# A change to a kernel

A Trainium2 kernel in Tile. Each change is traced through the code before it is run; then its result is given, and at the end why.

## The inputs

From the reference program:

~~~python
D_MODEL = 2048
BATCH = 1
SEQ = 256
DEPTH = 1
N_META = 16
POOL_WIDTH = D_MODEL
POOL_WINDOWS = (2, 4, 8, 16)
N_POOL_GROUPS = len(POOL_WINDOWS)
POOL_GROUP = POOL_WIDTH // N_POOL_GROUPS
CONV_WIDTH = D_MODEL
CONV_K = 3
N_BRANCHES = 2
FFN_HIDDEN = ((8 * D_MODEL // 3 + 255) // 256) * 256
IN_PROJ_WIDTH = POOL_WIDTH + 3 * CONV_WIDTH + N_BRANCHES * D_MODEL
EPS = 1e-6
kernel_name = "hybrid_pool_shortconv_gated_block"
_drawn_inputs = setup_inputs
def setup_inputs(seed: int = 0) -> dict:
    key = jax.random.key(seed)
    ks = jax.random.split(key, 16)
    f32 = jnp.float32
    nrm = lambda k, shape, scale: jax.random.normal(k, shape, f32) * scale
    return {
        "x": nrm(ks[0], (BATCH, SEQ, D_MODEL), 1.0),
        "meta_tokens": nrm(ks[1], (N_META, D_MODEL), 1.0),
        "norm_mix_g": 1.0 + nrm(ks[2], (D_MODEL,), 0.02),
        "w_in": nrm(ks[3], (D_MODEL, IN_PROJ_WIDTH), D_MODEL ** -0.5),
        "b_gate": nrm(ks[4], (N_BRANCHES * D_MODEL,), 0.02),
        "pool_w": nrm(ks[5], (N_POOL_GROUPS, POOL_GROUP, POOL_GROUP), POOL_GROUP ** -0.5),
        "pool_scale": 1.0 + nrm(ks[6], (POOL_WIDTH,), 0.02),
        "conv_w": nrm(ks[7], (CONV_K, CONV_WIDTH), CONV_K ** -0.5),
        "conv_out_w": nrm(ks[8], (CONV_WIDTH, D_MODEL), CONV_WIDTH ** -0.5),
        "w_o": nrm(ks[9], (D_MODEL, D_MODEL), D_MODEL ** -0.5),
        "norm_ffn_g": 1.0 + nrm(ks[10], (D_MODEL,), 0.02),
        "w_gate_up": nrm(ks[11], (D_MODEL, 2 * FFN_HIDDEN), D_MODEL ** -0.5),
        "w_down": nrm(ks[12], (FFN_HIDDEN, D_MODEL), FFN_HIDDEN ** -0.5),
        "norm_final_g": 1.0 + nrm(ks[13], (D_MODEL,), 0.02),
    }
def setup_inputs(seed=0):
    import zlib
    import numpy as np
    out = dict(_drawn_inputs(seed))
    spreads = {}
    factors = {'norm_mix_g': 2.862,
     'b_gate': 8.0,
     'pool_scale': 26.689,
     'norm_ffn_g': 14.405,
     'norm_final_g': 7.683}
    for name, (base, spread) in spreads.items():
        noise = np.random.default_rng([zlib.crc32(name.encode()), seed]).standard_normal(out[name].shape)
        drawn = base * np.exp(spread * noise) if base else spread * noise
        out[name] = __import__('jax').numpy.asarray(drawn.astype(out[name].dtype))
    for name, factor in factors.items():
        out[name] = (out[name] * factor).astype(out[name].dtype)
    return out
~~~

## The kernel

This version passes the check below. Lines that stand in the diff are not repeated here, as marked.

~~~python
from contextlib import ExitStack
import concourse.bass as bass
import concourse.tile as tile
from concourse import mybir
from concourse._compat import with_exitstack
from concourse.masks import make_identity
F32 = mybir.dt.float32
F32R = mybir.dt.float32r
AF = mybir.ActivationFunctionType
ALU = mybir.AluOpType
PSUM = bass.MemoryType.PSUM
P = 128
D = 2048
KT = D // P
NMETA = 16
SEQ = 256
T = NMETA + SEQ
HALO = 2
NH = SEQ + HALO
WINDOWS = (2, 4, 8, 16)
GT = KT // len(WINDOWS)
FF = 5632
FT = FF // P
EPS = 1e-6
CH = 8
HEAD = CH // 2
RAWS = 5
RING = 3
BW = 4
BC = BW * P
NC = D // BC
NB = SEQ // P
FC = FF // BC
# ... lines 34 to 40 stand in the diff
def block_kernel(ctx: ExitStack, tc: tile.TileContext, xT, xn, gfin, consts, spread, weights, out):
    nc = tc.nc
    one = ctx.enter_context(tc.tile_pool(name="one", bufs=1))
    apool = ctx.enter_context(tc.tile_pool(name="apool", bufs=1))
    wraw = ctx.enter_context(tc.tile_pool(name="wraw", bufs=RAWS))
    whi = ctx.enter_context(tc.tile_pool(name="whi", bufs=RING))
# ... lines 47 to 53 stand in the diff
    cst = one.tile([P, CPAD], F32, name="cst")
    xall = one.tile([P, KT, T], F32, name="xall", tag="stream")
    ones = one.tile([P, P], F32, name="ones")
    ident = one.tile([P, P], F32, name="ident")
    nc.scalar.dma_start(out=cst[:, :NCONST], in_=consts)
    nc.vector.memset(ones, 1.0)
    def col(base, j):
        return cst[:, base + j : base + j + 1]
    state = {"tile": 0, "loaded": 0, "cut": 0, "ready": 0, "bank": 0}
    def bank(tag=None):
        if tag is None:
            tag = "qc"[state["bank"] % 2]
            state["bank"] += 1
        return ps.tile([P, 512], F32, name="acc", tag=tag, bufs=4)
    def ring(name, n=SEQ):
        return tmp.tile([P, n], F32, name=name, tag="ring", bufs=10)
    def keep(name, slot):
        return tmp.tile([P, NH], F32, name=name, tag=f"keep{slot}")
    dummy = bank()
    for _ in range(WARM):
        nc.tensor.matmul(out=dummy[:, :P], lhsT=ones, rhs=ones, start=True, stop=True)
    make_identity(nc, ident)
    raws = {}
    n_chunks = weights.shape[0]
    def load(c, eng=None, parts=1):
        raw = wraw.tile([P, CH * P], F32, name="raw")
        step = CH * P // parts
        for s in range(0, CH * P, step):
# ... lines 82 to 94 stand in the diff
    def split_weights(j, parts=1):
        kind, c = jobs[j]
        if kind == 1:
            raw = raws.pop(c)
            hi, lo = part(j)
            step = CH * P // parts
            for s in range(0, CH * P, step):
                q = slice(s, s + step)
                cut(hi[:, q], lo[:, q], raw[:, q])
            splits[j] = hi, lo
        else:
            r0, r1_ = raws.pop(c), raws.pop(c + 1)
            b12, b11, b22, b21 = r0[:, :BC], r0[:, BC:], r1_[:, :BC], r1_[:, BC:]
            ta = sums.tile([P, 2 * BC], F32, name="ta")
            td = sums.tile([P, 2 * BC], F32, name="td")
            (ah, al), (bh, bl), (ch, cl), (dh, dl) = [part(j) for _ in range(4)]
            nc.vector.tensor_tensor(out=ta[:, :BC], in0=b11, in1=b12, op=ALU.add)
            cut(bh[:, :BC], bl[:, :BC], b11)
            nc.vector.tensor_tensor(out=ta[:, BC:], in0=b12, in1=b22, op=ALU.add)
            nc.vector.tensor_tensor(out=td[:, :BC], in0=ta[:, :BC], in1=b22, op=ALU.add)
            nc.vector.tensor_tensor(out=td[:, BC:], in0=td[:, :BC], in1=b21, op=ALU.add)
            cut(ah, al, ta)
            cut(dh, dl, td)
            cut(ch, cl, r1_)
            splits[j] = {"b11": (bh[:, :BC], bl[:, :BC]),
                         "t1": (ah[:, :BC], al[:, :BC]), "t3": (ah[:, BC:], al[:, BC:]),
                         "t2": (dh[:, :BC], dl[:, :BC]), "t4": (dh[:, BC:], dl[:, BC:]),
                         "b22": (ch[:, :BC], cl[:, :BC]), "b21": (ch[:, BC:], cl[:, BC:])}
        state["ready"] = j + 1
        state["cut"] = c + (1 if kind == 1 else 2)
    def advance(j):
        held_tiles[:] = [h for h in held_tiles if h[0] >= j]
        splits.pop(j - 1, None)
        while True:
            while state["loaded"] < min(state["cut"] + RAWS, n_chunks):
# ... lines 130 to 136 stand in the diff
        c, i = divmod(state["tile"], CH)
        if i == 0:
            advance(c)
        state["tile"] += 1
        hi, lo = splits[c]
        return hi[:, i * P : (i + 1) * P], lo[:, i * P : (i + 1) * P]
    def next_block():
        c, i = divmod(state["tile"], CH)
        assert i % BW == 0
        if i == 0:
            advance(c)
        state["tile"] += BW
        hi, lo = splits[c]
        return hi[:, i * P : (i + BW) * P], lo[:, i * P : (i + BW) * P]
    def mm_rows(p, a, b, block, first, last):
        hi, lo = block
        t = slice(a.shape[-1] - SEQ + b * P, a.shape[-1] - SEQ + (b + 1) * P)
        nc.tensor.matmul(out=p, lhsT=a[:, 0, t], rhs=hi, start=first, stop=False)
        nc.tensor.matmul(out=p, lhsT=a[:, 0, t], rhs=lo, start=False, stop=False)
        nc.tensor.matmul(out=p, lhsT=a[:, 1, t], rhs=hi, start=False, stop=last)
    def rows(acts):
        ps_ = [bank() for _ in range(NB)]
        for k, a in enumerate(acts):
            blk = next_block()
            for b in range(NB):
                mm_rows(ps_[b], a, b, blk, k == 0, k == len(acts) - 1)
        return ps_
    def mm_pair(p, a, off, first, last):
        hi, lo = next_tile()
        nc.tensor.matmul(out=p, lhsT=hi, rhs=a[:, :, off : off + SEQ], start=first, stop=False)
        nc.tensor.matmul(out=p[:, :SEQ], lhsT=lo, rhs=a[:, 0, off : off + SEQ], start=False, stop=last)
    def mm_flat(p, a, off, n, first, last):
        hi, lo = next_tile()
        p = p[:, :n]
        nc.tensor.matmul(out=p, lhsT=hi, rhs=a[:, 0, off : off + n], start=first, stop=False)
        nc.tensor.matmul(out=p, lhsT=hi, rhs=a[:, 1, off : off + n], start=False, stop=False)
        nc.tensor.matmul(out=p, lhsT=lo, rhs=a[:, 0, off : off + n], start=False, stop=last)
    def pair(rhs, off=0):
        p = bank()
        for i, a in enumerate(rhs):
            mm_pair(p, a, off, i == 0, i == len(rhs) - 1)
        return p
    def flat(rhs, off, n):
        p = bank()
        for i, a in enumerate(rhs):
            mm_flat(p, a, off, n, i == 0, i == len(rhs) - 1)
        return p
    def join(p):
        b = ring("b")
        nc.scalar.copy(out=b, in_=p[:, SEQ : 2 * SEQ])
        t = ring("t")
        nc.vector.tensor_tensor(out=t, in0=p[:, :SEQ], in1=b, op=ALU.add)
        return t
    def binary(o, a, b, op=ALU.mult):
        nc.vector.tensor_tensor(out=o, in0=a, in1=b, op=op)
        return o
    def split(dst, src, scale=None):
        n = src.shape[-1]
        hi, lo = dst[:, 0, :n], dst[:, 1, :n]
        if scale is None:
            nc.scalar.copy(out=hi, in_=src)
            nc.vector.tensor_tensor(out=lo, in0=src, in1=hi, op=ALU.subtract)
        else:
# ... lines 200 to 211 stand in the diff
    def turn(src, make, tag=None):
        for j in range(0, BW, 2):
            p = bank(tag)
            for i in range(2):
                for b in range(NB):
# ... lines 217 to 244 stand in the diff
            nc.scalar.activation(out=acc, in_=src, func=AF.Square)
            return
        sq = ring("sq", src.shape[-1])
        nc.scalar.activation(out=sq, in_=src, func=AF.Square)
        binary(acc, acc, sq, ALU.add)
    def rsqrt(r, ms, sd, y, y2, m2):
        nc.scalar.activation(out=sd, in_=ms, func=AF.Sqrt)
        nc.vector.reciprocal(out=y, in_=sd)
        nc.vector.tensor_tensor(out=y2, in0=y, in1=y, op=ALU.mult)
        nc.vector.scalar_tensor_tensor(out=m2, in0=ms, scalar=-0.5, in1=y2, op0=ALU.mult, op1=ALU.mult)
        nc.vector.scalar_tensor_tensor(out=r, in0=m2, scalar=1.5, in1=y, op0=ALU.add, op1=ALU.mult)
    def mean(o, p):
        nc.vector.tensor_scalar(out=o, in0=p, scalar1=1.0 / D, scalar2=EPS, op0=ALU.mult, op1=ALU.add)
    def rstd(acc, n, name):
        tot = bank()
# ... lines 260 to 270 stand in the diff
    for c in range(KT * HEAD // CH):
        k0 = c * CH // HEAD
        k1 = k0 + CH // HEAD
        parts = 2 if c == 0 else 1
        if c == 0:
            for k in range(k0, k1):
                nc.sync.dma_start(out=xall[:, k : k + 1, :], in_=xT[:, k : k + 1, :])
        else:
            nc.sync.dma_start(out=xall[:, k0:k1, :], in_=xT[:, k0:k1, :])
        load(c, nc.scalar if c == 0 else None, parts)
        state["loaded"] = c + 1
    for c in range(KT * HEAD // CH):
        k0 = c * CH // HEAD
        k1 = k0 + CH // HEAD
        xsp += [wide(xall[:, k, :], col(C_GMIX, k)) for k in range(k0, k1)]
        held_tiles.clear()
        split_weights(c, 2 if c == 0 else 1)
        for k in range(k0, k1):
            for m in range(HEAD):
                cc, i = divmod(state["tile"], CH)
                state["tile"] += 1
                hi, lo = splits[cc]
                hi, lo = hi[:, i * P : (i + 1) * P], lo[:, i * P : (i + 1) * P]
                p, a, f, last = heads[m][:, : SEQ + w0], xsp[k], NMETA - w0, k == KT - 1
                nc.tensor.matmul(out=p, lhsT=hi, rhs=a[:, 0, f:], start=k == 0, stop=False)
                nc.tensor.matmul(out=p, lhsT=hi, rhs=a[:, 1, f:], start=False, stop=False)
                nc.tensor.matmul(out=p, lhsT=lo, rhs=a[:, 0, f:], start=False, stop=last)
    acc1 = square_sum(T, "acc1")
    for k in range(KT):
        add_square(acc1, xall[:, k, :], k == 0)
    pooled = []
    def pool(j, p, r):
        w = WINDOWS[j // GT]
        n = SEQ + w
        u = binary(ring("u", n), p[:, :n], r[:, T - n :])
        s, lo, d = u, 0, 1
        while d < w:
            nxt = ring("win", n)
            nc.vector.tensor_tensor(out=nxt[:, lo + d :], in0=s[:, lo + d :], in1=s[:, lo : n - d], op=ALU.add)
            s, lo, d = nxt, lo + d, 2 * d
        pl = ring("pl")
        nc.vector.scalar_tensor_tensor(out=pl, in0=s[:, w:], scalar=1.0 / w, in1=u[:, w:],
                                       op0=ALU.mult, op1=ALU.subtract)
        pooled.append(narrow(pl, "a"))
    w = WINDOWS[HEAD // GT]
    p = flat(xsp, NMETA - w, SEQ + w)
    r1 = rstd(acc1, T, "r1")
    for j in range(HEAD):
        pool(j, heads[j], r1)
    pool(HEAD, p, r1)
# ... lines 321 to 332 stand in the diff
            o = ring("c1") if i == 1 else keep("cv", 1)[:, :SEQ]
# ... lines 334 to 349 stand in the diff
        def make(m, p):
# ... lines 351 to 402 stand in the diff
        j = state["job"]
        advance(j)
        state["job"] += 1
        return splits[j]
    def mm3(p, a, w, first, last):
        (ah, al), (wh, wl) = a, w
# ... lines 409 to 415 stand in the diff
        banks = {**plain, **prods}
        count = {k: 0 for k in banks}
        n_s = sum(s for _, s in plan)
        total = {k: n_s for k in prods}
        total.update({k: 2 * (len(plan) - n_s) + (n_s if k != "22" else -2 * held) for k in plain})
        def add(key, a, w):
            count[key] += 1
            mm3(banks[key], a, w, count[key] == 1, count[key] == total[key])
        def plain_step(f, k, w, keys):
            for key in keys:
                b, c = int(key[0]), int(key[1]) - 1
                add(key, f[f"a{b}{k + 1}"], [x[:, c * BC : (c + 1) * BC] for x in w])
        extra, kept = None, []
        for i, (m, s) in enumerate(plan):
            if m in late:
                late.pop(m)()
            if s:
                w = take()
                for key, a, b in UNIT:
                    add(key, forms[m][a], w[b])
            else:
                for k in range(2):
                    w = take()
                    if i < len(plan) - held:
                        plain_step(forms[m], k, w, ("11", "12", "21", "22"))
# ... lines 441 to 447 stand in the diff
                binary(e["12"], prods["p5"], e["12"], ALU.subtract)
# ... lines 449 to 457 stand in the diff
        for key in plain:
            b, cb = int(key[0]) - 1, 2 * g + int(key[1]) - 1
            h = hn[:, b, cb * BC : (cb + 1) * BC]
            binary(h, h, e[key], ALU.add)
        for key in plain:
            b, cb = int(key[0]) - 1, 2 * g + int(key[1]) - 1
            h = hn[:, b, cb * BC : (cb + 1) * BC]
            binary(h, plain[key], h, ALU.add)
            junk = tmr.tile([P, BC], F32, name="junk", tag="row", bufs=2)
            nc.scalar.activation(out=junk, in_=h, func=AF.Square, accum_out=sq2[:, b, cb : cb + 1])
        if g == 0:
            for b in range(NB):
                ms, s, sd = [st2[:, b, i : i + 1] for i in range(3)]
                binary(ms, sq2[:, b, 0:1], sq2[:, b, 1:2], ALU.add)
                mean(sd, ms)
                nc.scalar.activation(out=sd, in_=sd, func=AF.Sqrt)
                nc.vector.reciprocal(out=s, in_=sd)
    h_rows_of(2)
    h_rows_of(NC - 1)
    for b in range(NB):
        ms, s, sd, rest, r, y, y2, m2, sq = [st2[:, b, i : i + 1] for i in range(9)]
        binary(ms, ms, sq2[:, b, 2:3], ALU.add)
        binary(ms, ms, sq2[:, b, 3:4], ALU.add)
        mean(ms, ms)
        rsqrt(r, ms, sq, y, y2, m2)
        binary(rest, s, sd)
        nc.vector.tensor_scalar(out=rest, in0=rest, scalar1=-1.0, scalar2=2.0, op0=ALU.mult, op1=ALU.add)
        binary(rest, rest, sd)
        binary(rest, rest, r)
    a_rows = {}
    def turn_a(c, af, m0):
        def make(m, p):
            af[m0 + m] = pair_forms(p, lambda shape: slot(next(order), shape, F32R), m0 + m < 2)
        order = af["order"]
        turn(a_rows.pop(c), make, "q")
    def gate_up(c, late):
        plain, e, _, _ = group(hf, late)
        rest = [st2[:, b, 3:4] for b in range(NB)]
        out_ = []
        for b in range(NB):
            g, u = e[f"{b + 1}1"], e[f"{b + 1}2"]
            binary(g, plain[f"{b + 1}1"], g, ALU.add)
            sg = tmr.tile([P, BC], F32, name="sg", tag="row", bufs=2)
            nc.scalar.activation(out=sg, in_=g, func=AF.Sigmoid, scale=rest[b])
            binary(u, plain[f"{b + 1}2"], u, ALU.add)
            nc.vector.scalar_tensor_tensor(out=g, in0=g, scalar=rest[b], in1=sg, op0=ALU.mult, op1=ALU.mult)
            nc.vector.scalar_tensor_tensor(out=g, in0=u, scalar=rest[b], in1=g, op0=ALU.mult, op1=ALU.mult)
            out_.append(g)
        a_rows[c] = out_
    c = 0
    tail = {}
    for ci, n in enumerate(CHUNKS):
        af = {"order": iter(["a"] * slots["a"])}
        for i in range(n):
            late = {}
            if c == 0:
                late[KT // 2 - 4] = lambda: turn_h(NC - 2, "q")
                late[KT // 2 - 2] = lambda: turn_h(NC - 1, "q")
            elif i > 0:
                late[KT // 2 - 3] = lambda c=c, i=i: turn_a(c - 1, af, 2 * (i - 1))
            gate_up(c, late)
# ... lines 519 to 530 stand in the diff
        def square(b, i, q):
            nc.scalar.activation(out=junk[:, : q.stop - q.start], in_=hn[:, b, q], func=AF.Square,
                                 accum_out=sq[:, b, i : i + 1])
# ... lines 534 to 540 stand in the diff
                binary(base, sq[:, b, 0:1], part_, ALU.add)
                mean(base, base)
            elif i > 1:
                nc.vector.scalar_tensor_tensor(out=base if i < NC else ms, in0=part_, scalar=1.0 / D, in1=base,
                                               op0=ALU.mult, op1=ALU.add)
        def finish(b, between=lambda: None):
            ms, sd, y, y2, m2, r = [st[:, b, i : i + 1] for i in range(1, 7)]
# ... lines 548 to 554 stand in the diff
                    nc.vector.tensor_scalar(out=o, in0=o, scalar1=r, scalar2=None, op0=ALU.mult)
                (nc.sync if n_ < 2 else nc.scalar).dma_start(
                    out=out[b * P : (b + 1) * P, n_ * BC : (n_ + 1) * BC], in_=o)
        for g in range(NC // 2):
            late = {2 * n - 2: lambda: turn_a(c - 1, af, 2 * (n - 1))} if g == 0 else {}
            ends = last and g == NC // 2 - 1
            plain, e, kept, step = group(af, late, HELD if ends else 0)
            keys = [f"{b + 1}{i + 1}" for b in range(NB) for i in range(2)]
            for key in keys:
                b, cb = int(key[0]) - 1, 2 * g + int(key[1]) - 1
                h = hn[:, b, cb * BC : (cb + 1) * BC]
                binary(h, h, e[key], ALU.add)
            for key in keys:
                b, cb = int(key[0]) - 1, 2 * g + int(key[1]) - 1
                h = hn[:, b, cb * BC : (cb + 1) * BC]
                if ends and key == "22":
                    binary(h, plain[key], h, ALU.add)
                    lots = [slice(i * BC // 2, (i + 1) * BC // 2) for i in range(2)]
                    where = [slice(cb * BC + q.start, cb * BC + q.stop) for q in lots]
                    for i, q in enumerate(lots):
                        p = bank("q")[:, : BC // 2]
                        for n_, (f, k, w) in enumerate(kept):
                            mm3(p, f[f"a2{k + 1}"], [x[:, BC + q.start : BC + q.stop] for x in w], n_ == 0,
                                n_ == len(kept) - 1)
                        binary(h[:, q], p, h[:, q], ALU.add)
                        square(b, cb + i, where[i])
                    weigh(b, where[0])
                    gather(b, cb)
                    gather(b, cb + 1)
                    finish(b, lambda: weigh(b, where[1]))
                    continue
                for f, k, w in kept:
                    step(f, k, w, (key,))
                binary(h, plain[key], h, ALU.add)
                if last:
                    i, q = NC if cb == NC - 1 else cb, slice(cb * BC, (cb + 1) * BC)
                    square(b, i, q)
                    weigh(b, q)
                    gather(b, i)
                    if i == NC:
                        finish(b)
# ... lines 596 to 603 stand in the diff
def tiles_of(w):
    import numpy as np
    k, m = w.shape
    return np.asarray(w).reshape(k // P, P, m // P, P).transpose(2, 0, 1, 3)
def plan_of(n, at):
# ... lines 609 to 614 stand in the diff
    for n in CHUNKS:
        for i in range(n):
            at = (0, 3) if c + i == 0 else (1, 4) if (n - i) % 2 else (0, 3, 6)
            yield "up", c + i, 0, plan_of(KT // 2, at)
        for g in range(NC // 2):
            yield "down", c, g, plan_of(2 * n, (0,) if c + n == FC and g == 1 else (0, 3))
        c += n
def job_list(n_chunks):
    tail = [s for *_, plan in groups() for _, s in plan]
    c = n_chunks - 2 * len(tail)
    jobs = [(1, i) for i in range(c)]
    for s in tail:
        jobs += [(4, c)] if s else [(1, c), (1, c + 1)]
        c += 2
    return jobs
def by_rows(t):
    m, k = t.shape[:2]
    return t.reshape(m // BW, BW, k, P, P).transpose(0, 2, 1, 3, 4)
def stream_of(w_in, pool_w, conv_out_w, w_o, w_gate_up, w_down):
    import numpy as np
    wi = tiles_of(w_in)
# ... lines 636 to 651 stand in the diff
                rows += blocks[::-1] if s else blocks
    total = sum(r.size for r in rows) // (P * P)
    out = np.empty((total // CH, P, CH, P), wi.dtype)
    flat, i = out.transpose(0, 2, 1, 3), 0
    for r in rows:
        for t in r.reshape(-1, P, P):
            flat[i // CH, i % CH] = t
            i += 1
    return out.reshape(total // CH, P, CH * P)
def kernel(x, meta_tokens, norm_mix_g, w_in, b_gate, pool_w, pool_scale, conv_w, conv_out_w, w_o,
           norm_ffn_g, w_gate_up, w_down, norm_final_g):
    import numpy as np
    import concourse.bacc as bacc
    from concourse.bass_utils import run_bass_kernel_spmd
    def cols(v):
        return np.asarray(v).reshape(-1, P).T
    seq = np.concatenate([np.asarray(meta_tokens), np.asarray(x)[0]], axis=0)
    arrays = {
        "xT": np.ascontiguousarray(seq.reshape(T, KT, P).transpose(2, 1, 0)),
        "xn": np.ascontiguousarray(np.asarray(x)[0].reshape(NB, P, D).transpose(1, 0, 2)),
        "gfin": np.ascontiguousarray(np.broadcast_to(np.asarray(norm_final_g), (P, D))),
        "consts": np.ascontiguousarray(np.concatenate(
            [cols(v) for v in (norm_mix_g, conv_w, norm_ffn_g)], axis=1)),
        "spread": np.ascontiguousarray(np.broadcast_to(
# ... lines 676 to 682 stand in the diff
    with tile.TileContext(nc) as tc:
        block_kernel(tc, *args)
    r = run_bass_kernel_spmd(nc, [arrays], core_ids=[0])
    return r.results[0]["out"].reshape(1, SEQ, D)
~~~

## The check

Each version is built for the chip and then run in the instruction-level simulator with its race detector on. The run must end, and the outputs must be finite and agree with the reference within bounds. A version can fail by a data race, a semaphore race, a deadlock, NaN or inf, wrong values, a read of memory that it has not written, or a refusal by the build. The simulator fills memory that was never written with NaN and refuses most reads of bytes that still belong to an earlier tile. Tile gives a tile its slot at its first write; tiles of one tag take their slots in the order in which the code first writes them, while other ready work may be reordered; a deadlock over slots is found when the kernel is built. The race detector takes semaphore waits and drains, with what follows from them, as order. Queue order serves between TensorE's matmuls and transposes, except in the row-tile case below; on another engine it does not order a compute instruction's write after an earlier compute instruction's read, whatever the distance. It also counts as data races, when nothing orders them, two engines on one PSUM bank and 32-partition quadrant, reads included; two matmuls from different row tiles of one tiling mode into one bank and quadrant; and two Pool instructions in which different Q7 cores both read or both write the same 16 partitions, the cores being counted from each operand's start partition. A wait on an engine's compute instruction covers its earlier compute instructions. Most reads of SBUF or PSUM bytes last written under another tensor's name are refused, padding included.

## Change 1, to the kernel above

~~~diff
--- before.py
+++ after.py
@@ -34,7 +34,7 @@
 C_GMIX, C_CONV, C_GFFN = 0, 16, 64
 NCONST = 80
 CPAD = 96
-SPAD = 38
+SPAD = 60
 TPAD = 320
 T0 = TPAD - T
 @with_exitstack
@@ -47,7 +47,7 @@
     wlo = ctx.enter_context(tc.tile_pool(name="wlo", bufs=RING))
     ps = ctx.enter_context(tc.tile_pool(name="ps", bufs=4, space=PSUM))
     scope = ExitStack()
-    bpool = scope.enter_context(tc.tile_pool(name="bpool", bufs=KT))
+    bpool = scope.enter_context(tc.tile_pool(name="bpool", bufs=KT - 2 * MIXED))
     spool = scope.enter_context(tc.tile_pool(name="spool", bufs=KT))
     early = ExitStack()
     tmp = early.enter_context(tc.tile_pool(name="tmp", bufs=1))
@@ -82,13 +82,13 @@
             (eng or nc.sync).dma_start(out=raw[:, s : s + step], in_=weights[c, :, s : s + step])
         raws[c] = raw
     jobs, held_tiles, splits = job_list(n_chunks), [], {}
-    homes = [(whi, wlo)]
+    homes = [whi], [wlo]
     def part(j):
-        used = [sum(1 for _, h in held_tiles if h == i) for i in range(len(homes))]
+        used = [sum(1 for _, h in held_tiles if h == i) for i in range(len(homes[0]))]
         i = used.index(min(used))
         assert used[i] < RING
         held_tiles.append((j, i))
-        return (homes[i][0].tile([P, CH * P], F32R, name="hi"), homes[i][1].tile([P, CH * P], F32R, name="lo"))
+        return [home[i].tile([P, CH * P], F32R, name=n) for home, n in zip(homes, ("hi", "lo"))]
     def cut(hi, lo, raw):
         nc.scalar.copy(out=hi, in_=raw)
         nc.vector.tensor_tensor(out=lo, in0=raw, in1=hi, op=ALU.subtract)
@@ -130,7 +130,7 @@
                 load(state["loaded"])
                 state["loaded"] += 1
             r = state["ready"]
-            if r == len(jobs) or len(held_tiles) + jobs[r][0] > RING * len(homes):
+            if r == len(jobs) or len(held_tiles) + jobs[r][0] > RING * len(homes[0]):
                 return
             split_weights(r)
     def next_tile():
@@ -200,12 +200,14 @@
             nc.scalar.activation(out=hi, in_=src, func=AF.Copy, scale=scale)
             nc.vector.scalar_tensor_tensor(out=lo, in0=src, scalar=scale, in1=hi, op0=ALU.mult, op1=ALU.subtract)
         return dst[:, :, :n]
-    def wide(src, scale):
-        return split(spool.tile([P, 2, TPAD], F32R, name="xp")[:, :, T0:], src, scale)
+    def wide(src, scale=None):
+        return split(spool.tile([P, 2, TPAD], F32R, name="xp", tag="xp")[:, :, T0:], src, scale)
     slots = {"a": 20, "x": 8}
     def slot(tag, shape, dt=F32):
         if tag == "b":
-            return bpool.tile(shape, dt, name="zact")
+            return bpool.tile(shape, dt, name="zact", tag="b")
+        if tag == "s":
+            return spool.tile(shape, dt, name="hp", tag="xp")
         return apool.tile(shape, dt, name="act", tag=tag, bufs=slots[tag])
     def narrow(src, tag):
         return split(slot(tag, [P, 2, SEQ], F32R), src)
@@ -217,28 +219,29 @@
                     q = i * SEQ + b * P
                     nc.tensor.transpose(out=p[:, q : q + P], in_=src[b][:, (j + i) * P : (j + i + 1) * P], identity=ident)
             make(j // 2, p)
+    def forms_of(*t):
+        return {f"a{b + 1}{i + 1}": tuple(t[i][:, h, t[i].shape[-1] - SEQ + b * P :][:, :P] for h in range(2))
+                for i in range(2) for b in range(NB)}
     def pair_forms(p, tile_of, strassen, g=(None, None)):
         if not strassen:
             t = [split(tile_of([P, 2, SEQ]), p[:, i * SEQ : (i + 1) * SEQ], g[i]) for i in range(2)]
-            return {f"a{b + 1}{i + 1}": (t[i][:, 0, b * P : (b + 1) * P], t[i][:, 1, b * P : (b + 1) * P])
-                    for i in range(2) for b in range(NB)}
-        f = tmr.tile([P, 8, P], F32, name="f", tag="f", bufs=1)
-        pv = p.rearrange("p (i b t) -> p i b t", i=2, b=NB)
-        for i, dst in enumerate((f[:, 0:8:7, :], f[:, 1:3, :])):
-            if g[i] is None:
-                nc.scalar.copy(out=dst, in_=pv[:, i])
-            else:
-                nc.scalar.activation(out=dst, in_=pv[:, i], func=AF.Copy, scale=g[i])
-        binary(f[:, 3], f[:, 7], f[:, 2], ALU.subtract)
-        binary(f[:, 5], f[:, 0], f[:, 7], ALU.subtract)
-        binary(f[:, 4], f[:, 3], f[:, 0], ALU.subtract)
-        binary(f[:, 6], f[:, 1], f[:, 4], ALU.add)
+            return forms_of(*t)
+        f, d = [slot("x", [P, 4, P]) for _ in range(2)]
+        if g[0] is None:
+            nc.scalar.copy(out=f, in_=p)
+        else:
+            for i in range(2):
+                nc.scalar.activation(out=f[:, 2 * i : 2 * i + 2, :], in_=p[:, i * SEQ : (i + 1) * SEQ], func=AF.Copy,
+                                     scale=g[i])
+        binary(d[:, 0], f[:, 1], f[:, 3], ALU.subtract)
+        binary(d[:, 2], f[:, 0], f[:, 1], ALU.subtract)
+        binary(d[:, 1], d[:, 0], f[:, 0], ALU.subtract)
+        binary(d[:, 3], f[:, 2], d[:, 1], ALU.add)
         forms = {}
-        for h in range(2):
+        for names, src in zip(FORMS, (f, d)):
             hi, lo = tile_of([P, 4, P]), tile_of([P, 4, P])
-            cut(hi, lo, f[:, 4 * h : 4 * h + 4, :])
-            for i in range(4):
-                forms[FORMS[4 * h + i]] = (hi[:, i, :], lo[:, i, :])
+            cut(hi, lo, src)
+            forms.update({n: (hi[:, i, :], lo[:, i, :]) for i, n in enumerate(names)})
         return forms
     def add_square(acc, src, first):
         if first:
@@ -260,11 +263,11 @@
         nc.tensor.matmul(out=tot[:, :n], lhsT=ones, rhs=acc, start=True, stop=True)
         ms = ring("ms", n)
         mean(ms, tot[:, :n])
-        r = one.tile([P, n], F32, name=name)
+        r = tmp.tile([P, n], F32, name=name)
         rsqrt(r, ms, ring("sd", n), ring("y", n), ring("y2", n), ring("m2", n))
         return r
     def square_sum(n, name):
-        return one.tile([P, n], F32, name=name, tag="ssq")
+        return tmp.tile([P, n], F32, name=name, tag="ssq")
     xsp = []
     heads = [bank() for _ in range(HEAD)]
     w0 = WINDOWS[0]
@@ -321,12 +324,29 @@
     for j in range(HEAD + 1, KT):
         w = WINDOWS[j // GT]
         pool(j, flat(xsp, NMETA - w, SEQ + w), r1)
-    rh, rs = r1[:, T - NH :], r1[:, NMETA:]
-    zs = []
+    for k in range(KT):
+        x = xall[:, k, :]
+        nc.vector.scalar_tensor_tensor(out=x, in0=x, scalar=col(C_GMIX, k), in1=r1, op0=ALU.mult, op1=ALU.mult)
+    xsp = [wide(xall[:, k, :]) for k in range(KT)]
+    yp = {}
+    for c in range(NC):
+        sp = slot("b", [P, BC])
+        nc.gpsimd.dma_start(out=sp, in_=spread[:, 2, c * BC : (c + 1) * BC])
+        for b, p in enumerate(rows(pooled[c * GT : (c + 1) * GT])):
+            yp[b, c] = binary(slot("a", [P, BC]), p, sp)
+    xf, zf = [], []
+    for m in range(KT // 2):
+        if m < MIXED:
+            xm = slot("x", [P, BC])
+            for i in range(2):
+                nc.scalar.copy(out=xm[:, i * SEQ : (i + 1) * SEQ], in_=xall[:, 2 * m + i, NMETA:])
+            xf.append(pair_forms(xm, lambda shape: slot("ax"[m % 2], shape, F32R), True))
+        else:
+            xf.append(forms_of(*xsp[2 * m : 2 * m + 2]))
     for j in range(KT):
-        gc = binary(keep("gc", 0), flat(xsp, NMETA - HALO, NH)[:, :NH], rh)
-        v = binary(ring("v", NH), flat(xsp, NMETA - HALO, NH)[:, :NH], rh)
-        q = binary(ring("q", NH), gc, v)
+        gc = keep("gc", 0)
+        nc.scalar.copy(out=gc, in_=flat(xsp, NMETA - HALO, NH)[:, :NH])
+        q = binary(ring("q", NH), flat(xsp, NMETA - HALO, NH)[:, :NH], gc)
         y = ring("c0")
         nc.scalar.activation(out=y, in_=q[:, :SEQ], func=AF.Copy, scale=col(C_CONV, j))
         for i in (1, 2):
@@ -334,16 +354,17 @@
             nc.vector.scalar_tensor_tensor(out=o, in0=q[:, i : i + SEQ], scalar=col(C_CONV + i * KT, j), in1=y,
                                            op0=ALU.mult, op1=ALU.add)
             y = o
-        g = binary(ring("g"), join(pair(xsp, NMETA)), rs)
-        zs.append(narrow(binary(ring("z"), g, y), "b"))
-    r1p = one.tile([P, NB], F32, name="r1p")
-    p = bank()
-    for b in range(NB):
-        t = slice(NMETA + b * P, NMETA + (b + 1) * P)
-        nc.tensor.transpose(out=p[:, b * P : (b + 1) * P], in_=r1[:, t], identity=ident)
-    for b in range(NB):
-        nc.vector.tensor_copy(out=r1p[:, b : b + 1], in_=p[:, b * P : b * P + 1])
+        g = join(pair(xsp, NMETA))
+        if j % 2 == 0:
+            zm = slot("x", [P, BC])
+        binary(zm[:, j % 2 * SEQ : (j % 2 + 1) * SEQ], g, y)
+        if j % 2:
+            united = j // 2 < MIXED
+            zf.append(pair_forms(zm, lambda shape: slot("a" if united else "b", shape, F32R), united))
     early.close()
+    for homes_, n in zip(homes, ("whi2", "wlo2")):
+        homes_.append(scope.enter_context(tc.tile_pool(name=n, bufs=RING)))
+    sums = scope.enter_context(tc.tile_pool(name="sums", bufs=1))
     tmr = scope.enter_context(tc.tile_pool(name="tmr", bufs=1))
     sf, s_rows = {}, {}
     def turn_s(c, tag=None):
@@ -351,52 +372,6 @@
             m += 2 * c
             sf[m] = pair_forms(p, lambda shape: slot("a", shape, F32R), m < 2)
         turn(s_rows.pop(c), make, tag)
-    def gates(bias):
-        gs = []
-        for b, p in enumerate(rows(xsp)):
-            g = slot("x", [P, BC])
-            nc.vector.scalar_tensor_tensor(out=g, in0=p, scalar=r1p[:, b : b + 1], in1=bias, op0=ALU.mult, op1=ALU.add)
-            nc.scalar.activation(out=g, in_=g, func=AF.Sigmoid)
-            gs.append(g)
-        return gs
-    for c in range(NC):
-        sp = tmr.tile([P, 3, BC], F32, name="sp", tag="sp", bufs=1)
-        nc.gpsimd.dma_start(out=sp, in_=spread[:, :, c * BC : (c + 1) * BC])
-        ga = gates(sp[:, 0, :])
-        for g in ga:
-            binary(g, g, sp[:, 2, :])
-        if c > 0:
-            turn_s(c - 1)
-        gb = gates(sp[:, 1, :])
-        for b, p in enumerate(rows(pooled[c * GT : (c + 1) * GT])):
-            binary(ga[b], p, ga[b])
-        for b, p in enumerate(rows(zs)):
-            binary(gb[b], p, gb[b])
-            binary(gb[b], gb[b], ga[b], ALU.add)
-        s_rows[c] = gb
-    scope.close()
-    homes.append(tuple(scope.enter_context(tc.tile_pool(name=n, bufs=RING)) for n in ("whi2", "wlo2")))
-    sums = scope.enter_context(tc.tile_pool(name="sums", bufs=1))
-    tmr = scope.enter_context(tc.tile_pool(name="tmr", bufs=1))
-    after = ExitStack()
-    hpool = after.enter_context(tc.tile_pool(name="hpool", bufs=KT + 2 * STRASSEN))
-    hn = one.tile([P, NB, D], F32, name="hn", tag="stream")
-    nc.gpsimd.dma_start(out=hn, in_=xn)
-    sq2 = one.tile([P, NB, NC], F32, name="sq2")
-    st2 = one.tile([P, NB, SPAD], F32, name="st2")
-    hf, h_rows = {}, {}
-    def h_rows_of(c):
-        h_rows[c] = []
-        for b in range(NB):
-            r = slot("x", [P, BC])
-            nc.scalar.activation(out=r, in_=hn[:, b, c * BC : (c + 1) * BC], func=AF.Copy, scale=st2[:, b, 1:2])
-            h_rows[c].append(r)
-    def turn_h(c, tag=None):
-        def make(m, p):
-            m += 2 * c
-            hf[m] = pair_forms(p, lambda shape: hpool.tile(shape, F32R, name="hp"), m < STRASSEN,
-                               [col(C_GFFN, 2 * m + i) for i in range(2)])
-        turn(h_rows.pop(c), make, tag)
     state["job"] = state["tile"] // CH
     plans = iter([plan for *_, plan in groups()])
     def take():
@@ -409,7 +384,7 @@
         nc.tensor.matmul(out=p, lhsT=ah, rhs=wh, start=first, stop=False)
         nc.tensor.matmul(out=p, lhsT=ah, rhs=wl, start=False, stop=False)
         nc.tensor.matmul(out=p, lhsT=al, rhs=wh, start=False, stop=last)
-    def group(forms, late, held=0):
+    def group(forms, late, held=0, home="x"):
         plan = next(plans)
         plain = {k: bank("c") for k in ("11", "12", "21", "22")}
         prods = {k: bank("q") for k in ("p1", "p5", "p6", "p7")}
@@ -441,7 +416,7 @@
                     else:
                         kept.append((forms[m], k, w))
             if s and all(not x for _, x in plan[i + 1 :]):
-                e = {k: slot("x", [P, BC]) for k in plain}
+                e = {k: slot(home, [P, BC]) for k in plain}
                 nc.scalar.copy(out=e["11"], in_=prods["p1"])
                 binary(e["12"], prods["p6"], e["11"], ALU.add)
                 binary(e["21"], prods["p7"], e["12"], ALU.add)
@@ -449,9 +424,53 @@
                 binary(e["22"], prods["p5"], e["21"], ALU.subtract)
                 extra = e
         return plain, extra, kept, plain_step
+    ys = one.tile([P, NB, D], F32, name="ys", tag="stream")
+    def places(plain, g):
+        for key in plain:
+            b, cb = int(key[0]) - 1, 2 * g + int(key[1]) - 1
+            yield key, b, cb, slice(cb * BC, (cb + 1) * BC)
+    for g in range(NC // 2):
+        plain, e, _, _ = group(zf, {})
+        for key, b, cb, q in places(plain, g):
+            binary(ys[:, b, q], plain[key], e[key], ALU.add)
+    for g in range(NC // 2):
+        late = {2: lambda: [turn_s(c, "q") for c in range(NC // 2)]} if g else {}
+        gates = []
+        for i in range(2):
+            bias = []
+            for cb in (2 * g, 2 * g + 1):
+                bias.append(slot("b", [P, BC]))
+                nc.gpsimd.dma_start(out=bias[-1], in_=spread[:, i, cb * BC : (cb + 1) * BC])
+            plain, e, _, _ = group(xf, late, home="b")
+            for key, b, cb, q in places(plain, g):
+                binary(e[key], plain[key], e[key], ALU.add)
+                binary(e[key], e[key], bias[cb - 2 * g], ALU.add)
+                nc.scalar.activation(out=e[key], in_=e[key], func=AF.Sigmoid)
+            for key, b, cb, q in places(plain, g):
+                binary(e[key], e[key], ys[:, b, q] if i else yp[b, cb])
+            gates.append(e)
+        for key, b, cb, q in places(plain, g):
+            s_rows.setdefault(cb, []).append(binary(gates[1][key], gates[1][key], gates[0][key], ALU.add))
+    hn = one.tile([P, NB, D], F32, name="hn", tag="stream")
+    nc.gpsimd.dma_start(out=hn, in_=xn)
+    sq2 = one.tile([P, NB, NC], F32, name="sq2")
+    st2 = one.tile([P, NB, SPAD], F32, name="st2")
+    hf, h_rows = {}, {}
+    def h_rows_of(c):
+        h_rows[c] = []
+        for b in range(NB):
+            r = slot("x", [P, BC])
+            nc.scalar.activation(out=r, in_=hn[:, b, c * BC : (c + 1) * BC], func=AF.Copy, scale=st2[:, b, 1:2])
+            h_rows[c].append(r)
+    def turn_h(c, tag=None):
+        def make(m, p):
+            m += 2 * c
+            hf[m] = pair_forms(p, lambda shape: slot("b" if m < 2 else "s", shape, F32R), m < STRASSEN,
+                               [col(C_GFFN, 2 * m + i) for i in range(2)])
+        turn(h_rows.pop(c), make, tag)
     for g in range(NC // 2):
         if g == 0:
-            late = {KT // 2 - 2: lambda: turn_s(NC - 1, "q")}
+            late = {3: lambda: [turn_s(c, "q") for c in range(NC // 2, NC)]}
         else:
             late = {KT // 2 - 2: lambda: [(h_rows_of(i), turn_h(i, "q")) for i in range(2)]}
         plain, e, _, _ = group(sf, late)
@@ -519,12 +538,13 @@
             c += 1
         last = ci == len(CHUNKS) - 1
         if last:
-            after.close()
-            fin = scope.enter_context(tc.tile_pool(name="fin", bufs=1))
-            gf = fin.tile([P, D], F32, name="gf")
-            nc.gpsimd.dma_start(out=gf, in_=gfin)
-            hg = fin.tile([P, NB, D], F32, name="hg")
-            junk = fin.tile([P, BC], F32, name="junk")
+            gf, hg, junk = {}, {}, slot("b", [P, BC])
+            for c_ in range(NC):
+                gf[c_] = slot("s", [P, BC])
+                nc.gpsimd.dma_start(out=gf[c_], in_=gfin[:, c_ * BC : (c_ + 1) * BC])
+                for b in range(NB):
+                    hg[b, c_] = slot("b", [P, BC])
+            fin = tmr
             sq = fin.tile([P, NB, NC + 1], F32, name="sq")
             st = fin.tile([P, NB, 7], F32, name="st")
             preload = fin.tile([P, 1], F32, name="preload")
@@ -534,7 +554,9 @@
             if i == 0:
                 nc.scalar.activation(out=preload, in_=ones[:, 0:1], func=AF.Sqrt)
         def weigh(b, q):
-            nc.vector.tensor_tensor(out=hg[:, b, q], in0=hn[:, b, q], in1=gf[:, q], op=ALU.mult)
+            c_ = q.start // BC
+            r = slice(q.start - c_ * BC, q.stop - c_ * BC)
+            nc.vector.tensor_tensor(out=hg[b, c_][:, r], in0=hn[:, b, q], in1=gf[c_][:, r], op=ALU.mult)
         def gather(b, i):
             base, ms, part_ = st[:, b, 0:1], st[:, b, 1:2], sq[:, b, i : i + 1]
             if i == 1:
@@ -548,7 +570,7 @@
             between()
             rsqrt(r, ms, sd, y, y2, m2)
             for n_ in (0, 2, 1, 3):
-                o = hg[:, b, n_ * BC : (n_ + 1) * BC]
+                o = hg[b, n_]
                 if n_ == 2:
                     nc.scalar.activation(out=o, in_=o, func=AF.Copy, scale=r)
                 else:
@@ -596,8 +618,9 @@
     scope.close()
 HELD = 3
 STRASSEN = 3
+MIXED = 2
 CHUNKS = (4, 4, 3)
-FORMS = ("a11", "a12", "a22", "s1", "s2", "s3", "s4", "a21")
+FORMS = ("a11", "a21", "a12", "a22"), ("s1", "s2", "s3", "s4")
 UNIT = (("p1", "a11", "b11"), ("p5", "s1", "t1"), ("p6", "s2", "t2"), ("p7", "s3", "t3"),
         ("11", "a12", "b21"), ("12", "s4", "b22"), ("21", "a22", "t4"))
 WARM = 12
@@ -609,6 +632,10 @@
     marked, plain = iter(range(len(at))), iter(range(len(at), n))
     return [(next(marked), True) if i in at else (next(plain), False) for i in range(n)]
 def groups():
+    for what in ("conv", "gates"):
+        for g in range(NC // 2):
+            for w in (what,) if what == "conv" else ("gate 0", "gate 1"):
+                yield w, 0, g, plan_of(KT // 2, (2, 5))
     for g in range(NC // 2):
         yield "out", 0, g, plan_of(KT // 2, ((2, 5), (0, 3))[g])
     c = 0
@@ -636,16 +663,15 @@
     wp = np.concatenate([tiles_of(g) for g in np.asarray(pool_w)])
     wc, wo, wg, wd = (tiles_of(w) for w in (conv_out_w, w_o, w_gate_up, w_down))
     rows = [wi[:HEAD].transpose(1, 0, 2, 3)] + [wi[j] for j in range(HEAD, KT)]
+    rows += [by_rows(wp[c * BW : (c + 1) * BW]) for c in range(NC)]
     for j in range(KT):
         rows += [wi[2 * KT + j], wi[3 * KT + j], wi[KT + j]]
-    for c in range(NC):
-        j, k = c * BW, (c + 1) * BW
-        rows += [by_rows(w[j:k]) for w in (wi[4 * KT : 5 * KT], wi[5 * KT :], wp, wc)]
+    of = {"conv": wc, "gate 0": wi[4 * KT : 5 * KT], "gate 1": wi[5 * KT :], "out": wo, "up": wg, "down": wd}
     for what, c, g, plan in groups():
         if what == "up":
             w, k0, c1, c2 = wg, 0, c * BW, FT + c * BW
         else:
-            w, k0, c1, c2 = wo if what == "out" else wd, c * BW, 2 * g * BW, (2 * g + 1) * BW
+            w, k0, c1, c2 = of[what], c * BW, 2 * g * BW, (2 * g + 1) * BW
         for m, s in plan:
             for k in (k0 + 2 * m, k0 + 2 * m + 1):
                 blocks = [w[c1 : c1 + BW, k], w[c2 : c2 + BW, k]]
@@ -676,7 +702,8 @@
             np.concatenate([np.asarray(b_gate), np.asarray(pool_scale)]).reshape(1, 3, D), (P, 3, D))),
         "weights": stream_of(w_in, pool_w, conv_out_w, w_o, w_gate_up, w_down),
     }
-    nc = bacc.Bacc("TRN2", target_bir_lowering=False, num_devices=1)
+    nc = bacc.Bacc("TRN2", target_bir_lowering=False, num_devices=1,
+                   dynamic_dma_scratch_size=2048)
     args = [nc.dram_tensor(n, v.shape, mybir.dt.from_np(v.dtype), kind="ExternalInput").ap()
             for n, v in arrays.items()]
     args.append(nc.dram_tensor("out", (SEQ, D), F32, kind="ExternalOutput").ap())
~~~

### Trace

1. Hunks, in order.
- `SPAD` 38 to 60 widens `st2`; `bpool` gets `KT - 2 * MIXED` = 12 slots; `homes` becomes two lists.
- `wide` gets tag "xp"; `slot` adds "s" (`spool`, tag "xp") and tag "b".
- `forms_of` is new; `pair_forms` takes `f, d` from tag "x".
- `r1`, `acc1` move to `tmp`.
- `xall` is normalised in place, and `xsp` is rebuilt.
- New tiles: `sp` ("b"), `yp` ("a"), `xm` and `zm` ("x"), `xf`, `zf`.
- `whi2`, `wlo2`, `sums` open beside `bpool`, `spool`; `hpool` goes.
- `group` takes `home`; `ys` joins tag "stream"; conv and gate groups are new.
- `hf` uses "b" and "s"; `gf`, `hg`, `junk` become slots.
- `FORMS`, `groups`, `stream_of` change; DMA scratch becomes 2048.

2. Tag "xp", 16 slots. The first `xsp` is last read by `pool(15, flat(xsp, ...))`, traced before the rebuild, so new tile k takes a released slot. New `xsp[0:4]` is still read by `flat` in the conv loop. All sixteen are released by the end of the last gate group. `hf` then takes "s": m=2 four tiles, m=3..7 two each, 14. `gf` adds 4, after the last `gate_up` has been traced; 14 + 4 exceeds 16, so two wait for `hf` releases that depend only on earlier code.

3. Tag "a", 20 slots, up to the conv loop.
- `pooled` holds 16.
- c=0: `yp[0,0]`, `yp[1,0]` make 18, and `pooled[0:4]` frees after `rows`, 14.
- Each later trip nets minus 2, ending at 8 `yp`.
- `xf[0]` has `"ax"[0]` = "a": 12. `zf[0]`, `zf[1]`: four each, 20.
The tag is exactly full, with no further request until `turn_s`.

4. Tag "x", 8 slots.
- m=0: `xm`, `f`, `d` are transient.
- m=1: `xm`, `f`, `d` plus four `xf[1]` tiles is 7 at most. The four stay until the last gate group.
- Conv loop, j=1 and j=3: 4 + `zm` + `f` + `d` = 7.
- Conv groups, `home="x"`: 4 + 4 `e` = 8. Does g=1 need a ninth? Its `e` waits for `binary(ys[...], plain[key], e[key])` of g=0, earlier on VectorE, which frees all four.
- That write of `ys` needs the single "stream" slot. `xall` is last read by `wide` and the `xm` copies, both done.
- `turn_s(0, "q")` inside gate g=1: 4 + `f`, `d` = 6.

5. Tag "b", 12 slots. `sp` is transient. `zf[2..7]` take two tiles each, exactly 12.
- Gate g=0, i=0: two `bias` wait for `zf` releases in conv g=1, which does not depend on them. With `e`: 6.
- i=1: `gates[0]` 4 + bias 2 + `e` 4 = 10. After the sum, four `s_rows` tiles remain.
- g=1, i=0: 4 + 2 bias; `late[2]` fires. `plan_of(8, (2, 5))` gives m order 2, 3, 0, 4, 5, 1, 6, 7, so m=2 is plan index 0 and both turns run before any product. They free the four. Then `e`: 6.
- g=1, i=1: `late` was emptied by `late.pop(m)`; peak 10, four remain.
- Out g=0: `late[3]` fires at index 1 and consumes `s_rows[2]`, `s_rows[3]`, giving `sf[4..7]`; `sf[4]` is first used at index 3.
- Out g=1: `turn_h(0)` writes `hf[0]`, `hf[1]`, 8 tiles.
- Last chunk: `junk` and 8 `hg` are first written in the down groups, after `hf` is released: 9 of 12.

6. Tag "a" at `turn_s`. After the conv groups `zf[0:2]` frees 8, and gate g=0, i=0 frees `yp[b,0]`, `yp[b,1]`: live are 4 `yp` + 4 `xf[0]` = 8. `turn_s(0)` gives m=0, 1, four tiles each: 16. `turn_s(1)` gives m=2, 3, two each: 20. Full again, and fitting. `turn_s(2)`, `turn_s(3)` need 8 more in out g=0, when `yp` and `xf[0]` are gone: 12 + 8 = 20.

7. PSUM. `prods` are four "q" tiles of a four-slot tag, and `turn(..., "q")` needs the same tag. Slots come at first write. In gate g=1 the turns precede the first product at index 2. In out g=0 the turns sit at index 1, again before index 2. In out g=1, plan (0, 3) gives m order 0, 2, 3, 1, 4, 5, 6, 7; `late[6]` fires after the products were evacuated at index 3, so the banks are free.

8. Strassen forms. In `p` the column is `i * SEQ + b * P`, so `f[0..3]` = a11, a21, a12, a22, matching the new `FORMS[0]`. Old: s1 = a21 − a22, s3 = a11 − a21, s2 = s1 − a11, s4 = a12 + s2. New: `d[:, 0]` = f1 − f3, `d[:, 2]` = f0 − f1, `d[:, 1]` = d0 − f0, `d[:, 3]` = f2 + d1. The four agree. `xm` and `zm` use the same layout. All of `d` is written before `cut`. `forms_of` offsets by `shape[-1] - SEQ`: 16 for `xsp` (width 272), 0 for width 256.

9. Operand shapes. `nc.scalar.copy(out=f, in_=p)` pairs `[P, 4, P]` with `[P, 512]`, and the scaled form pairs `[P, 2, P]` with `[P, 256]`. Both sides are contiguous with equal counts, 512 and 256. Whether the builder wants equal rank is not printed, and the Trainium skill does not say; the element order is right.

10. Values and stream. `xall` becomes x·g·r1 after `add_square` and the first `wide` read it; Tile tracks that write after those reads. `gc`, `q`, `g` drop `rh`, `rs` accordingly. `spread` index 2 is `pool_scale`, 0 and 1 the gate biases; gate 0 multiplies `yp`, gate 1 `ys`, as before. Stream: `wp` blocks are 4 × 16 tiles, read by `rows` as 4 blocks of 4 per c; then 16 × 48 tiles; then conv g0, g1, gate 0/1 per g, the order `group` is called. Does `advance` cut a kind-4 job before `sums` exists? Before `early.close()`, `len(homes[0])` = 1 limits held tiles to 3; the first conv jobs are kind 1, and a kind-4 job needs 4. `advance` at the last early job c cuts c+2 only.

11. SBUF per partition after `early.close()`, in bytes.
- `one`: `cst` 384, stream 17408, `ones` and `ident` 1024, `sq2` 32, `st2` 480: 19328.
- `apool` 28 × 2048 = 57344; `wraw` 20480; `whi`, `wlo` 24576.
- `bpool` 24576; `spool` 16 × 2560 = 40960; `whi2`, `wlo2` 24576; `sums` 8192.
- `tmr`: "row" 4096, `sq` 40, `st` 56, `preload` 4, padded 4256.
Total 224288. The Trainium skill, "SBUF — State Buffer", gives 224 KiB active, 229376; less the 2048 scratch, 227328. About 3000 bytes remain. The early phase swaps 37024 for `tmp`: ring 10 × 1088, two keeps 2112, `r1` and `ssq` 2176, smaller.

12. GpSimd DMAs with the smaller scratch. `sp`, `bias`, `gf` are `[128, 512]` copies with contiguous rows, and `hn` one `[128, 4096]` copy. How the ring capacity is enforced is not printed. `hn` waits for the release of `ys`, last read in gate g=1, i=1; no `bias` DMA is queued behind it, and `sf` work does not need it before the out epilogue.

13. Weighing. No fault was followed to a failure. Tags "a", "b" and "x" each reach their limit exactly without exceeding it, and space fits by about 3 KB. The riskiest new access is `turn_s(c, "q")` inside gate g=1, closed by `plan_of(KT // 2, (2, 5))`, which puts m=2 first. Residual risks are a build refusal on space, rank or scratch, then a slot deadlock. The forecast is a pass.

Verdict before the run: it passes the check (chance of passing: 66 in 100).

### Result

The version deadlocked.

~~~text
DeadlockException: Deadlock detected!
Tile acc_12522 (needed by I-12523, InstMatmult from kernel.py::220) is waiting for a slot of tag 'q' of pool 'ps' (bufs=4); all of that tag's slots are held by acc_12372, acc_12373, acc_12374, acc_12375.
Tile hi_12784 (needed by I-12786, InstTensorCopy from kernel.py::93) is waiting for a slot of tag 'hi' (without tag= or offset=, a tile's tag is its name) of pool 'whi' (bufs=3); all of that tag's slots are held by hi_12690, hi_12748, hi_12752.
Tile acc_12738 (needed by I-12772, InstMatmult from kernel.py::384) is waiting for a slot of tag 'c' of pool 'ps' (bufs=4); all of that tag's slots are held by acc_12368, acc_12369, acc_12370, acc_12371.
Tile hi_12802 (needed by I-12804, InstTensorCopy from kernel.py::93) is waiting for a slot of tag 'hi' (without tag= or offset=, a tile's tag is its name) of pool 'whi2' (bufs=3); all of that tag's slots are held by hi_12696, hi_12750, hi_12754.
Tile raw_12788 (needed by I-12789, InstDMACopy from kernel.py::82) is waiting for a slot of tag 'raw' (without tag= or offset=, a tile's tag is its name) of pool 'wraw' (bufs=5); all of that tag's slots are held by raw_12658, raw_12694, raw_12700, raw_12768, raw_12770.
If the tiles on a line above must be live at the same time, raise bufs= for their tag or give some of them another tag.
  line 710, in kernel: with tile.TileContext(nc) as tc:
~~~

## Trying a fix

`acc_12522`, a transpose bank of `turn`, waits for the four `q` banks of a group, `acc_12372` to `acc_12375`. The ids likely place this in the last chunk (`n` = 3), `i` = 1. Its plan (0, 3, 6) runs m as 0, 3, 4, 1, 5, 6, 2, 7, so `late[5]` fires at index 4, while the products are evacuated after index 6. The change moved `f`, `d` of `pair_forms` into tag "x". Tag order puts them before `e`; `f` needs the transposes, these need the product banks, and those need `e`. The other lines follow from this. The repair puts the Strassen turn after evacuation. Key 7 is last in every such plan; a separate tag would need 4096 bytes where about 3000 remain.

~~~diff
--- before.py
+++ after.py
@@ -534,5 +534,5 @@
                 late[KT // 2 - 2] = lambda: turn_h(NC - 1, "q")
             elif i > 0:
-                late[KT // 2 - 3] = lambda c=c, i=i: turn_a(c - 1, af, 2 * (i - 1))
+                late[KT // 2 - 1] = lambda c=c, i=i: turn_a(c - 1, af, 2 * (i - 1))
             gate_up(c, late)
             c += 1
~~~

At key 7 the four `e` tiles are written first, so the product banks drain before the transposes ask for them. Tag "x" then holds two `a_rows`, four `e` and `f`, `d`: exactly 8. The forms are first read in the down groups, so the later turn is early enough. The down plans already turn after evacuation. The remaining risk is a second fault in the final slots, in space or in values, which the deadlock hid. Chance of passing: 85 in 100.

The patched version passed the check.

The build now orders every instruction and the check passes, which bears out the write-order cycle; the patched version was not run on a chip. The patch cures the fault for the check and keeps the whole change. It gives up the earlier place of `turn_a` in every `gate_up` with `i > 0`: also in the plans `(1, 4)`, which evacuate before key 5, and for the turns without Strassen forms, which take no "x" slot. By the printed plans, key 7 for the `i == 1` turn of the last chunk alone would have broken this cycle.

## Why change 1 failed

The deciding rule is the check's: tiles of one tag are first written in the order in which the code writes them. A tile can therefore wait for a slot that is free, because an earlier tile of its tag has not been written yet.

The passing kernel had the same `late` key and the same plan, but `f` had its own tag "f". No order bound it to `e`, so the turn could slide past the evacuation.

On a chip. The build stops while the instructions are being ordered, so no program exists and nothing reaches a chip.

The trace in hindsight. No step traced the turns inside the gate-up groups. Step 4 ended at `turn_s(0, "q")` and weighed occupancy and releases, not the write order within the tag. Step 7 noted that "`turn(..., "q")` needs the same tag" as `prods`, but tested only gate g=1, out g=0 and out g=1. Neither mentions `turn_a`, which the diff leaves untouched, although it calls the rewritten `pair_forms`.

The printed code showed the case. `CHUNKS = (4, 4, 3)` with `(1, 4) if (n - i) % 2 else (0, 3, 6)` gives i=1 the plan `(1, 4)` in the first two chunks, where m=5 follows the evacuation. Only in the third does a turn with `m0 + m < 2` meet the plan `(0, 3, 6)`. Counting slots could not find it, since tag "x" needs no ninth.

Step 13's "No fault was followed to a failure" rested on that gap, and so did its choice of `turn_s(c, "q")` in gate g=1 as the riskiest access: that turn precedes the products, while the one in `turn_a` came between them. The space sum of step 11 recounts to 224288. The trace named no second fault, and the patched version showed none in the check.

To carry over. When a helper's scratch tile moves from a private tag to a shared one, visit every caller, unchanged ones included, for every plan the loop constants produce. Check whether a later tile of that tag must be written before the scratch tile's own input can get its slot.
